# A change to a kernel

A Trainium2 kernel in raw Bass. Each change is traced through the code before it is run; then its result is given, and at the end why.

## The inputs

From the reference program:

~~~python
D_MODEL = 1024
BATCH = 1
SEQ = 512
DEPTH = 2
RET_HEADS = 4
RET_DK = 128
RET_DV = 128
RET_CHUNK = 128
ROPE_BASE = 10000.0
GDN_HEADS = 4
GDN_DK = 128
GDN_DV = 128
GDN_CHUNK = 64
SHORT_CONV = 4
RET_WIDTH = RET_HEADS * RET_DV
GDN_WIDTH = GDN_HEADS * GDN_DV
MIX0_OUT = RET_WIDTH + GDN_WIDTH
MIX0_SPLITS = (RET_HEADS * RET_DK, RET_HEADS * RET_DK, RET_WIDTH, RET_WIDTH,
               GDN_HEADS * GDN_DK, GDN_HEADS * GDN_DK, GDN_WIDTH, GDN_WIDTH,
               GDN_HEADS, GDN_HEADS)
MIX0_IN = sum(MIX0_SPLITS)
D_RNN = D_MODEL
LRU_BLOCKS = 8
LRU_BLOCK = D_RNN // LRU_BLOCKS
LRU_CONV = 4
LRU_C = 8.0
D_FF = ((8 * D_MODEL // 3 + 127) // 128) * 128
FFN_CONV = 3
EPS = 1e-6
N_EVEN = (DEPTH + 1) // 2
N_ODD = DEPTH // 2
HEAD_DIM = 64
SB_HEADS = 8
SWA_HEADS = 8
SWA_KV_HEADS = 2
WINDOW = 128
BLOCK = 128
D_FF_2 = 4 * D_MODEL
ROPE_THETA = 10000.0
NORM_EPS = 1e-6
N_BRANCHES = 2
SB_WIDTH = SB_HEADS * HEAD_DIM
SWA_Q_WIDTH = SWA_HEADS * HEAD_DIM
def setup_inputs(seed=0):
    out = dict(first_inputs(seed))
    for name, value in second_inputs(seed + 1).items():
        if name != "x":
            out[name + "_2"] = value
    return out
def setup_inputs(seed=0):
    import zlib
    import numpy as np
    out = dict(_drawn_inputs(seed))
    spreads = {}
    factors = {'gdn_out_gain': 4.845,
     'lru_b_a': 8.0,
     'lru_b_x': 8.0,
     'ffn_conv_b': 4.536,
     'mix_norm_g_2': 4.674,
     'q_norm_g_2': 8.0,
     'k_norm_g_2': 8.0,
     'sinks_2': 8.0}
    for name, (base, spread) in spreads.items():
        noise = np.random.default_rng([zlib.crc32(name.encode()), seed]).standard_normal(out[name].shape)
        drawn = base * np.exp(spread * noise) if base else spread * noise
        out[name] = __import__('jax').numpy.asarray(drawn.astype(out[name].dtype))
    for name, factor in factors.items():
        out[name] = (out[name] * factor).astype(out[name].dtype)
    return out
~~~

## The kernel

This version passes the check below. Parts that the changes do not touch are left out, as marked.

~~~python
import numpy as np
import concourse.bass as bass
import concourse.mybir as mybir
F32 = mybir.dt.float32
F32R = mybir.dt.float32r
BF16 = mybir.dt.bfloat16
ALU = mybir.AluOpType
ACT = mybir.ActivationFunctionType
AX = mybir.AxisListType
P = 128
T = 512
D = 1024
KT = D // P
TC = T // P
# ... lines 15 to 21 left out
NEG = -1e30
# ... lines 23 to 32 left out
KEY_AT = [0, T, 2 * T - P, 3 * T - 3 * P]
KEYS = 4 * T - 6 * P
LRU_ORDER = [("lru_x", m) for m in range(6)] + [("lru_ax", 0), ("lru_x", 6), ("lru_x", 7)]
LRU_ORDER += [("lru_gate", 0), ("lru_gate", 1), ("lru_ax", 1)] + [("lru_gate", m) for m in range(2, LRU_TILES)]
def vector_layout():
    cols, at = {}, 0
    for name, n in (("norm_mix", 2 * KT), ("norm_ffn", 2 * KT), ("norm_final", KT),
                    ("gdn_conv", 4 * 12), ("gdn_gain", 1), ("a_log", HEADS), ("dt_bias", HEADS),
                    ("lru_conv", 4 * 8), ("lru_conv_b", 8), ("lru_b_a", 8), ("lru_b_x", 8),
                    ("lru_lambda", 8), ("ffn_conv", 2 * 3 * 44), ("ffn_conv_b", 2 * 44),
                    ("mix_norm2", 3 * KT), ("mlp_norm2", 2 * KT), ("q_gain2", 2), ("k_gain2", 2),
                    ("sinks2", 2 * 8)):
        cols[name] = at
# ... lines 46 to 52 stand in the diff
for _n, _w in CONST_W:
    CON[_n] = (NCON, _w)
    NCON += _w
NSMALL = 3 * P
GATES_WITH = [[(0, 0)], [(0, 1)], [(1, 0)], [(1, 1), (2, 0), (2, 1), (3, 0), (3, 1)]]
FIRST_PAIR = (3, 0, 1, 2)
def between_pairs(layer, pair):
    units = [("pair", layer, pair + 1, n) for n in range(4)] if pair < 3 else []
    return units + [("merge", layer, m, gate) for m, gate in GATES_WITH[pair]]
# ... lines 62 to 74 left out
    for layer in range(LAYERS2):
        units += [("kv", layer, n) for n in range(2)]
        units += [("pair", layer, 0, n) for n in FIRST_PAIR]
        for pair in range(4):
# ... lines 79 to 109 left out
    def mark(self, *event):
        self.n += 1
        self.plan[event] = self.n
        return self.sem, 1
    def at(self, *event):
        return self.sem, self.plan.get(event, 1)
    def now(self):
        return self.sem, self.n
# ... lines 118 to 120 left out
    def mark(self):
        return self.sem, 1
    def at(self, u):
        return self.sem, u + 1
class Arena:
    def __init__(self, nc, name, base):
        self.nc, self.name, self.at = nc, name, base
    def take(self, name, shape, dt=F32):
        size = int(np.prod(shape[1:])) * (2 if dt == BF16 else 4)
        t = self.nc.alloc_sbuf_tensor_at(f"{name}_{self.name}", shape, dt, offset=self.at)
        self.at += -(-size // 32) * 32
        return t
class Kernel:
    def __init__(self, nc, plans, wstream, w_vec, w_con, xT, out):
        self.nc = nc
        self.wstream, self.w_vec, self.w_con, self.xT, self.out = wstream, w_vec, w_con, xT, out
        self.pe_done = Done(nc.alloc_semaphore("pe_done"), plans.setdefault("pe", {}))
        self.act_done = Done(nc.alloc_semaphore("act_done"), plans.setdefault("act", {}))
        self.dve_done = Done(nc.alloc_semaphore("dve_done"), plans.setdefault("dve", {}))
# ... lines 140 to 150 left out
        self.att_loaded = nc.alloc_semaphore("att_loaded")
# ... lines 152 to 154 left out
        sbuf = arena.take
# ... lines 156 to 162 left out
        self.y_hi = sbuf("y_hi", [P, KT, T], F32R)
        self.y_lo = sbuf("y_lo", [P, KT, T], F32R)
# ... lines 165 to 172 left out
        self.scale = sbuf("scale", [P, T])
        self.base = arena.at
        self.lru_g = Arena(nc, "k", gates_at).take("lru_g", [P, KT, T])
        self.bank = [nc.alloc_psum_tensor(f"bank{b}", [P, T], F32) for b in range(8)]
        self.ident, self.ones, self.halves = (self.con[:, CON[n][0]:CON[n][0] + P] for n in ("ident", "ones", "halves"))
    def vcol(self, name, i=0, n=1):
        at = VEC[name] + i
        return self.vec[:, at:at + n]
    def const(self, name):
        at, w = CON[name]
        return self.w_con[:, at:at + w]
def mixer_memory(k):
    take = Arena(k.nc, "mix", k.base).take
    k.cos128, k.sin128, k.decay = take("cos", [P, T]), take("sin", [P, T]), take("decay", [P, T])
    k.tri_le, k.levels = take("tri_le", [P, P]), take("levels", [P, LEVELS, P])
# ... lines 188 to 195 left out
    k.pj = take("pj", [P, KEYS])
# ... lines 197 to 208 left out
    take = Arena(k.nc, "lru", k.base).take
    k.lpad = [take(f"pad{j}", [P, T + 3]) for j in range(2)]
    k.xr, k.rr, k.aa = take("xr", [P, LRU_TILES, T]), take("rr", [P, LRU_TILES, T]), take("aa", [P, LRU_TILES, T])
    k.aa2, k.th = take("aa2", [P, 2, T]), take("th", [P, 2, T])
    k.ii = take("ii", [P, 2, T])
    k.c8, k.half_b = take("c8", [P, 3, LRU_TILES]), take("half_b", [P, 2, LRU_TILES])
# ... lines 215 to 221 stand in the diff
    k.gates = take("gates", [P, KEPT_GATES, 2, T])
    shared = arena.at
    k.ffn_mem[1] = ffn_memory(k, arena)
# ... lines 225 to 234 stand in the diff
    k.wvt = take("wvt", [P, TC, P])
    k.p_t, k.pT = take("p_t", [P, TC, 2 * P]), take("pT", [P, TC, 2 * P])
    k.st = take("st", [P, 5, TC])
    k.zk, k.zwk = take("zk", [P, 2, T]), take("zwk", [P, 2, T])
    arena.at = shared
    k.g_t = take("g_t", [P, 2, 2, T])
    k.m_hi, k.m_lo = take("m_hi", [P, KT, T], F32R), take("m_lo", [P, KT, T], F32R)
    arena.at = shared
    k.rel = take("rel", [P, 2, T])
def memory(k):
    k.ffn_mem = {0: ffn_memory(k, Arena(k.nc, "ffn", k.base))}
    mixer_memory(k)
    lru_memory(k)
    attention_memory(k)
class Fill:
    def __init__(self, units, piece):
        self.units, self.piece, self.at = list(units), piece, 0
# ... lines 252 to 262 left out
def interleave(*tasks):
    order = sorted((first + (last - first) * (i + 1) / n, j)
                   for j, (_, n, first, last) in enumerate(tasks) for i in range(n))
    for _, j in order:
# ... lines 267 to 292 stand in the diff
    return x[:, c * P:c * P + P]
def head_rows(half):
    return slice(half * 64, half * 64 + 64), slice(64 - half * 64, 128 - half * 64)
def by_tile(x):
    return x[:].rearrange("p (c i) -> p c i", c=TC)
def pe_program(k):
    pe, bank = k.nc.tensor, k.bank
    act_done, dve_done, unit_done, lo_done = k.act_done, k.dve_done, k.unit_done, k.lo_done
    mark = k.pe_done.mark
    emptied = {}
    def product(dst, slot, b, rh, rl, start, stop):
        wh = k.w_hi[:, slot, b * P:b * P + P]
        wl = k.w_lo[:, slot, b * P:b * P + P]
        pe.matmul(dst, wh, rh, start=start, stop=False)
        pe.matmul(dst, wh, rl, start=False, stop=False)
        return pe.matmul(dst, wl, rh, start=False, stop=stop)
# ... lines 309 to 349 left out
    def sum_squares(dst, src, stage):
        pe.wait_ge(*(k.pool_done if stage == ("ffn", 0) else dve_done).at("ssum", stage, KT - 1))
        pe.matmul(dst, k.ones, src[:], start=True, stop=True).then_inc(*mark("norm", stage))
# ... lines 353 to 376 left out
        mm = pe.transpose(ch(bank[3], c), ch(k.mrot, c), k.ident)
# ... lines 378 to 383 left out
    pe.matmul(bank[7][:, 0:HEADS * TC], k.ones, g2, start=True, stop=True).then_inc(*mark("g_sums"))
    def norm_sums(hd, which):
        src, b = (k.k_sq[:], 7) if which == "k" else (k.q_sq, 5 if hd > 0 else 3)
        pe.wait_ge(*act_done.at(which + "_sq", hd))
        pe.matmul(bank[b][:], k.ones, src, start=True, stop=True).then_inc(*mark(which + "_sum", hd))
# ... lines 389 to 393 left out
    def mixer_head(hd, fill):
# ... lines 395 to 471 left out
        for c in range(TC):
# ... lines 473 to 475 left out
            pe.matmul(bank[6][:, 0:P], ch(mk, c), k.state[:], start=True, stop=True).then_inc(*mark("ws", hd, c))
# ... lines 477 to 486 left out
            if c == 1:
                pe.wait_ge(*act_done.at("ret_sq", hd))
                pe.matmul(bank[3][:], k.ones, k.sq, start=True, stop=True).then_inc(*mark("ret_sum", hd))
            pe.wait_ge(*dve_done.at("vnew", hd, c))
            pe.matmul(bank[4][:, 0:P], ch(k.kt, c), k.vnew[:], start=True, stop=True).then_inc(*mark("kv", hd, c))
            pe.matmul(ch(bank[7], c), k.vnew[:], ch(k.dec, c), start=False, stop=True).then_inc(*mark("o", hd, c))
        fill.part(1 if following else 2)
        pe.wait_ge(*act_done.at("o_sq", hd))
        pe.matmul(bank[2][:], k.ones, k.sq, start=True, stop=True).then_inc(*mark("o_sum", hd))
# ... lines 496 to 567 left out
    pe.wait_ge(*act_done.at("scale", "lru"))
# ... lines 569 to 586 left out
    wave_by_tile([("lru_out", m) for m in range(KT)], k.y_hi, k.y_lo, "added", lambda kk: ("lru_y", kk), (0, 0))
    conv_ffn(1)
    def final_sums():
        pe.wait_ge(*dve_done.at("ssum2", "final", KT - 1))
        pe.matmul(bank[7][:], k.ones, k.ssum[:], start=True, stop=True)
        pe.matmul(bank[6][:], k.ones, k.ssum2[:], start=True, stop=True).then_inc(*mark("norm", "final"))
    def stick(layer, pair):
# ... lines 594 to 640 stand in the diff
        yield
        pe.wait_ge(*act_done.at("wq_sq", *at))
        pe.matmul(bank[6][:], k.halves, k.sq, start=True, stop=True).then_inc(*mark("wq_sum", *at))
        yield
# ... lines 645 to 648 left out
        for half in range(2):
# ... lines 650 to 654 left out
            for n in range(TC):
                s = score_view(k, n)
                if n == 0:
                    pe.matmul(s[:, 0:P], k.id_b[:], k.mask_b[:, P:2 * P], start=True, stop=True)
                    pe.matmul(s[:, P:2 * P], k.id_b[:], k.mask_b[:, 3 * P:4 * P], start=True, stop=False)
                    mm = pe.matmul(s[:, P:2 * P], k.wq[:, 0:P], k.zwk[:, half, 0:P], start=False, stop=True)
                else:
                    pe.matmul(s, k.id_b[:], k.mask_b[:, 2 * P:4 * P], start=True, stop=False)
                    mm = pe.matmul(s, k.wq[:, n * P:n * P + P], k.zwk[:, half, (n - 1) * P:(n + 1) * P],
# ... lines 664 to 687 left out
    def attention(layer):
# ... lines 689 to 694 left out
        if layer == 1:
            pe.wait_ge(*act_done.at("scale", ("att", 1)))
# ... lines 697 to 700 left out
        pe.matmul(bank[6][:], k.halves, k.sq, start=True, stop=True).then_inc(*mark("wk_sum", layer))
        first.rest()
        for pair in range(4):
            interleave(*pair_tasks(stick(layer, pair), window(layer, pair), Fill(between_pairs(layer, pair), fill_piece)))
    def merge(layer):
        for m in range(KT):
# ... lines 707 to 713 left out
            for b in range(KT):
                if m == 0:
                    pe.wait_ge(*dve_done.at("att_y", layer, b))
# ... lines 717 to 719 left out
    for layer in range(LAYERS2):
# ... lines 721 to 725 left out
        for g in range(MLP_GROUPS):
# ... lines 727 to 733 left out
            wave([("mlp_down", layer, g, m) for m in range(KT)], k.y_hi, k.y_lo, "added",
                 lambda kk: ("mlp_y", layer, g, kk))
def act_program(k):
    act, bank, vcol = k.nc.scalar, k.bank, k.vcol
    pe_done, act_done, dve_done, unit_done = k.pe_done, k.act_done, k.dve_done, k.unit_done
    hi_done, mark, now = k.hi_done, act_done.mark, act_done.now
    def w_split():
# ... lines 741 to 743 left out
        act.wait_ge(k.raw_full[u % RAW], 16 * (u // RAW + 1))
        if u >= SPLIT:
            act.wait_ge(*unit_done.at(u - SPLIT))
        act.activation(k.w_hi[:, u % SPLIT, :], k.raw[:, u % RAW, :], ACT.Copy).then_inc(*hi_done.mark())
# ... lines 748 to 753 stand in the diff
        act.activation(dst, dst, ACT.Exp, scale=-0.5).then_inc(*mark(*event))
    def norm(stage):
        ln_exp_tables()
        act.wait_ge(*pe_done.at("norm", stage))
        inverse_root(k.scale[:], bank[7][:], 1.0 / D, "scale", stage)
    def summing(stage):
        return k.pool_done if stage == ("ffn", 0) else dve_done
    def next_x(stage, m, gain, both_gains=False):
        act.activation(k.x_hi[:, m, :], k.h[:, m, :], ACT.Copy, scale=gain).then_inc(*mark("x_hi", stage, m))
# ... lines 763 to 765 left out
        if both_gains:
            if m >= 2:
                act.wait_ge(*dve_done.at("ssum2", stage, m - 1))
            act.activation(k.rstd[:] if m > 0 else k.ssum2[:], k.h[:, m, :], ACT.Square,
                           scale=vcol("norm_final", m)).then_inc(*mark("h_sq2", stage, m))
# ... lines 771 to 796 left out
    def taps(hd, j):
        dst, w0 = (k.mq, k.mk, k.mv)[j][hd % 2], hd * 4 + j * 16
# ... lines 799 to 803 left out
        act.activation(dst[:], k.mpad[j][:, 3:], ACT.Copy, scale=vcol("gdn_conv", w0 + 3)).then_inc(*mark())
        for s in range(3):
            act.activation(k.taps[s], k.mpad[j][:, s:s + T], ACT.Copy,
                           scale=vcol("gdn_conv", w0 + s)).then_inc(*mark("taps", hd, j))
# ... lines 808 to 814 left out
    act.activation(k.col["beta"][:].rearrange("p h c -> p c h"), by_tile(bank[3])[:, :, 0:HEADS],
                   ACT.Sigmoid).then_inc(*mark("beta"))
    ln_exp_tables()
    act.wait_ge(*dve_done.at("dt"))
    act.activation(k.t8[1][:], k.t8[0][:], ACT.Abs).then_inc(*mark())
    act.wait_ge(*now())
    act.activation(k.t8[1][:], k.t8[1][:], ACT.Exp, scale=-1.0).then_inc(*mark())
    act.wait_ge(*now())
    act.activation(k.t8[1][:], k.t8[1][:], ACT.Ln, bias=1.0).then_inc(*mark())
    act.activation(k.neg_a[:], vcol("a_log", 0, HEADS), ACT.Exp).then_inc(*mark("neg_a"))
# ... lines 825 to 827 left out
    act.activation(k.col["egl"][:], bank[7][:, 0:HEADS * TC].rearrange("p (h c) -> p h c", h=HEADS),
                   ACT.Exp).then_inc(*mark())
    act.activation(k.col["kscale"][:], k.col["gc"][:], ACT.Exp).then_inc(*mark())
    act.activation(k.col["tail"][:], k.col["tail"][:], ACT.Exp).then_inc(*mark("tail"))
# ... lines 832 to 839 left out
    def norm_root(hd, which):
        dst, b = (k.k_sq[:], 7) if which == "k" else (k.q_sq, 5 if hd > 0 else 3)
# ... lines 842 to 850 left out
    def mixer_head(hd, fill):
# ... lines 852 to 854 left out
        at = CON["ret_decay"][0] + hd * T
        act.dma_start(k.decay[:], k.w_con[:, at:at + T]).then_inc(k.decay_loaded, 16)
        act.wait_ge(*dve_done.at("dec_log", hd))
        act.activation(k.dec[:], k.dec[:], ACT.Exp).then_inc(*mark("dec", hd))
        act.activation(k.expg[:], bank[5][:], ACT.Exp).then_inc(*mark("expg", hd))
# ... lines 860 to 864 left out
        act.activation(k.vt_r[:], by_tile(bank[2]), ACT.Copy).then_inc(*mark("vr_t", hd))
        fill.part(share[1])
        fill.part(share[2])
        for lev in range(1, LEVELS):
            act.wait_ge(*pe_done.at("xs", hd, lev))
            act.activation(k.xs[:], bank[4][:], ACT.Copy).then_inc(*mark("xs", hd, lev))
# ... lines 871 to 881 left out
        act.activation(k.mv[hd % 2][:], bank[4][:], ACT.Copy).then_inc(*mark("us", hd))
        act.activation(k.mk[hd % 2][:], bank[5][:], ACT.Copy).then_inc(*mark("wt", hd))
        for c in range(TC):
            fill.part()
            if c == 0:
# ... lines 887 to 890 left out
                act.activation(k.mrot[:], bank[2][:], ACT.Copy).then_inc(*mark("ret", hd))
# ... lines 892 to 900 left out
        act.activation(k.y_hi[:, hd, :], k.mrot[:], ACT.Copy).then_inc(*mark("mix_y", hd))
        act.wait_ge(*dve_done.at("o", hd))
        act.activation(k.y_hi[:, hd + HEADS, :], k.mv[hd % 2][:], ACT.Copy).then_inc(*mark("mix_y", hd + HEADS))
# ... lines 904 to 913 left out
    def conv_ffn(layer, next_stage, next_gain, next_at):
        norm(("ffn", layer))
        pad, cv = k.ffn_mem[layer]
        for first, n in FF_GROUPS:
            for i in range(first, first + n):
                for j in range(2):
# ... lines 920 to 925 left out
                    act.activation(cv[j][:], pad[j][:, 2:], ACT.Identity, scale=vcol("ffn_conv", m * 3 + layer * 132 + 2),
                                   bias=vcol("ffn_conv_b", m + layer * 44)).then_inc(*mark("tap", layer, i, j))
# ... lines 928 to 931 left out
                act.activation(k.y_hi[:, i - first, :], cv[1][:], ACT.Copy).then_inc(*mark("ffn_y", layer, i))
# ... lines 933 to 936 left out
    act.activation(k.c8[:, 0, :], vcol("lru_lambda", 0, LRU_TILES), ACT.Abs).then_inc(*mark())
    act.wait_ge(*now())
    act.activation(k.c8[:, 0, :], k.c8[:, 0, :], ACT.Exp, scale=-1.0).then_inc(*mark())
    act.wait_ge(*now())
    act.activation(k.c8[:, 0, :], k.c8[:, 0, :], ACT.Ln, bias=1.0).then_inc(*mark("lam_log"))
# ... lines 942 to 944 left out
    def lru_tap(m):
        act.wait_ge(*dve_done.at("pad", UNIT["lru_x", m]))
        act.activation(k.xr[:, m, :], k.lpad[m % 2][:, 3:], ACT.Identity, scale=vcol("lru_conv", m * 4 + 3),
                       bias=vcol("lru_conv_b", m)).then_inc(*mark("lru_tap", m))
    def lru_x_hi(m):
        act.wait_ge(*dve_done.at("lru_conv", m))
        act.activation(k.y_hi[:, m, :], k.xr[:, m, :], ACT.Copy).then_inc(*mark("lru_xr", m))
    def lru_ri(half, four):
        for n in range(4 * four, 4 * four + 4):
# ... lines 954 to 958 left out
            if n % 2 == 0:
                act.activation(k.rr[:, m, :], bank[4 + n % 4][:], ACT.Tanh, scale=0.5,
                               bias=k.half_b[:, 0, m:m + 1]).then_inc(*mark("lru_ri", half * 8 + n))
            else:
                if m >= 2:
                    act.wait_ge(*dve_done.at("lru_ix", m - 2))
                act.activation(k.ii[:, m % 2, :], bank[4 + n % 4][:], ACT.Tanh, scale=0.5,
                               bias=k.half_b[:, 1, m:m + 1]).then_inc(*mark("lru_ri", half * 8 + n))
        if four == 1:
            w_split()
    def lru_decay(m):
# ... lines 970 to 972 left out
        act.activation(k.aa[:, m, :], k.rr[:, m, :], ACT.Exp, scale=k.c8[:, 1, m:m + 1],
                       bias=k.c8[:, 1, m:m + 1]).then_inc(*mark("lru_a", m))
        if m >= 2:
            act.wait_ge(*dve_done.at("lru_root", m - 2))
        act.activation(k.aa2[:, j, :], k.rr[:, m, :], ACT.Exp, scale=k.c8[:, 2, m:m + 1],
                       bias=k.c8[:, 2, m:m + 1]).then_inc(*mark())
        act.activation(k.th[:, j, :], k.rr[:, m, :], ACT.Tanh, scale=k.c8[:, 0, m:m + 1],
                       bias=k.c8[:, 0, m:m + 1]).then_inc(*mark("lru_tanh", m))
    def lru_sqrt(half):
        for m in range(half * 4, half * 4 + 4, 2):
            act.wait_ge(*dve_done.at("lru_root", m + 1))
            both = k.rr[:, m:m + 2, :]
            act.activation(both, both, ACT.Sqrt, scale=0.25).then_inc(*mark("lru_sqrt", m))
# ... lines 986 to 992 left out
    def lru_y(m):
        act.wait_ge(*dve_done.at("lru_out", m))
        act.activation(k.y_hi[:, m, :], k.xr[:, m, :], ACT.Copy).then_inc(*mark("lru_y", m))
# ... lines 996 to 1040 left out
    lru_y(4)
    lru_y(5)
    lru_gate(7)
    lru_gelu(6)
# ... lines 1045 to 1052 stand in the diff
    ln_exp_tables()
    act.wait_ge(*pe_done.at("norm", "final"))
    inverse_root(k.rstd[:], bank[7][:], 1.0 / D, "rstd", "final")
    act.wait_ge(*dve_done.at("scale_sq"))
    inverse_root(k.scale[:], k.scale[:], 1.0 / D, "scale", "final")
    def window_squares(layer, m):
        act.wait_ge(*dve_done.at("fill", UNIT["pair", layer, m, 3]))
        act.activation(k.sq, k.lands[3][:], ACT.Square).then_inc(*mark("wq_sq", layer, m))
# ... lines 1061 to 1092 stand in the diff
        at = (layer, m)
# ... lines 1094 to 1101 stand in the diff
        yield
        yield
        for half in range(2):
# ... lines 1105 to 1116 stand in the diff
            yield
            act.wait_ge(*pe_done.at("pT", *at, half))
            for b in range(2):
                act.activation(k.pT[:, 2 * b:2 * b + 2, :], bank[6 + b][:].rearrange("p (n s) -> p n s", n=2),
                               ACT.Copy).then_inc(*mark("pT", *at, half))
# ... lines 1122 to 1124 left out
            act.activation(k.wo[r, :], bank[6][r, :], ACT.Copy).then_inc(*mark("wo", *at, half))
            yield
        act.wait_ge(*now())
        act.activation(k.y_hi[:, m + 4, :], k.wo[:], ACT.Copy).then_inc(*mark("att_y", layer, m + 4))
    def attention(layer):
# ... lines 1130 to 1132 left out
        first = Fill([("pair", layer, 0, n) for n in FIRST_PAIR], fill_piece)
# ... lines 1134 to 1136 left out
        act.activation(k.wvt[:], by_tile(bank[7]), ACT.Copy).then_inc(*mark("wvt", layer))
# ... lines 1138 to 1144 left out
        for pair in range(4):
            interleave(*pair_tasks(stick(layer, pair), window(layer, pair), Fill(between_pairs(layer, pair), fill_piece)))
    def merge(layer):
        for m in range(KT):
            j = m % 2
            g = k.gates[:, m] if m < KEPT_GATES else k.g_t[:, j]
            for gate in range(2):
# ... lines 1152 to 1156 left out
                act.activation(g[:, gate, :], g[:, gate, :], ACT.Sigmoid).then_inc(*mark("gates", layer, m, gate))
# ... lines 1158 to 1160 left out
            act.activation(k.m_hi[:, m, :], g[:, 0, :], ACT.Copy).then_inc(*mark("merged_hi", layer, m))
    for layer in range(LAYERS2):
# ... lines 1163 to 1166 left out
        for g in range(MLP_GROUPS):
            for i in range(KT):
# ... lines 1169 to 1174 left out
                act.activation(k.y_hi[:, i, :], k.rel[:, j, :], ACT.Copy).then_inc(*mark("mlp_y", layer, g, i))
# ... lines 1176 to 1184 left out
def dve_program(k):
    dve, bank, vcol = k.nc.vector, k.bank, k.vcol
    pe_done, act_done, dve_done, unit_done = k.pe_done, k.act_done, k.dve_done, k.unit_done
    mark, now = dve_done.mark, dve_done.now
# ... lines 1189 to 1196 left out
    def next_x(stage, m, gain, both_gains=False):
# ... lines 1198 to 1200 left out
        if m > 0 and stage != ("ffn", 0):
# ... lines 1202 to 1204 left out
            dve.tensor_tensor(k.ssum[:], k.ssum[:], k.sq2[:, m % 2, :], ALU.add).then_inc(*mark("ssum", stage, m))
        if m > 0 and both_gains:
            dve.wait_ge(*act_done.at("h_sq2", stage, m))
            dve.tensor_tensor(k.ssum2[:], k.ssum2[:], k.rstd[:], ALU.add).then_inc(*mark("ssum2", stage, m))
    def norm(stage):
        dve.wait_ge(*act_done.at("scale", stage))
    def scaled(dst, src, *event):
        return dve.tensor_tensor(dst, src, k.scale[:], ALU.mult).then_inc(*mark(*event))
    def down(units, stage=None, gain=None, gain_at=0, both_gains=False):
        for m, name in enumerate(units):
            u = UNIT[name]
            dve.wait_ge(*unit_done.at(u))
            dve.tensor_tensor(k.h[:, m, :], k.h[:, m, :], bank[BANK[name]][:], ALU.add).then_inc(*mark("added", u))
# ... lines 1218 to 1258 left out
    for c in range(TC):
        dve.tensor_tensor(k.t8[0][:, c, :], ch(bank[3], c)[:, HEADS:2 * HEADS], vcol("dt_bias", 0, HEADS),
                          ALU.add).then_inc(*mark("dt"))
    dve.wait_ge(*act_done.at("neg_a"))
    dve.scalar_tensor_tensor(k.t8[2][:], k.t8[0][:], 0.0, k.t8[1][:], ALU.max, ALU.add).then_inc(*mark())
# ... lines 1264 to 1295 left out
    def rope(x, rot, hd):
# ... lines 1297 to 1303 left out
        dve.tensor_tensor(x[:], x[:], rot[:], ALU.add).then_inc(*mark("rope", hd))
    def mixer_head(hd, fill):
# ... lines 1306 to 1318 left out
        dve.tensor_tensor(by_tile(k.dec), by_tile(k.dec), every_tile(k.tri_le[:, None, :]), ALU.mult).then_inc(*mark())
# ... lines 1320 to 1361 left out
        for c in range(TC):
            dve.wait_ge(*act_done.at("us", hd))
            dve.wait_ge(*pe_done.at("ws", hd, c))
            dve.tensor_tensor(k.vnew[:], ch(us, c), bank[6][:, 0:P], ALU.subtract).then_inc(*mark("vnew", hd, c))
            dve.wait_ge(*pe_done.at("kv", hd, c))
            dve.scalar_tensor_tensor(k.state[:], k.state[:], k.col["egl"][:, hd, c:c + 1], bank[4][:, 0:P], ALU.mult,
                                     ALU.add).then_inc(*mark("state", hd, c + 1))
# ... lines 1369 to 1394 left out
    def mix_out_piece(n, name, at):
        m, third = divmod(n * PARTS + at, 3)
        if third == 2:
            dve.wait_ge(*(unit_done.at(UNIT[name]) if at == PARTS - 1 else pe_done.at("mix_begun", m)))
            dve.tensor_tensor(k.h[:, m, :], k.h[:, m, :], bank[m % 2][:], ALU.add).then_inc(*mark("mix_begun", m))
# ... lines 1400 to 1406 left out
    for m in range(KT):
# ... lines 1408 to 1410 left out
        dve.tensor_tensor(k.h[:, m, :], k.h[:, m, :], bank[LATE_BANK[m]][:], ALU.add).then_inc(*mark("mix_added", m))
# ... lines 1412 to 1416 left out
    def conv_ffn(layer, next_stage, next_gain, next_at):
# ... lines 1418 to 1421 left out
        for first, n in FF_GROUPS:
            for i in range(first, first + n):
                for j in range(2):
# ... lines 1425 to 1430 left out
                    for s in range(2):
                        dve.wait_ge(*now())
                        dve.scalar_tensor_tensor(cv[j][:], pad[j][:, s:s + T], vcol("ffn_conv", w0 + s), cv[j][:],
                                                 ALU.mult, ALU.add).then_inc(*mark("conv", layer, i, j))
# ... lines 1435 to 1451 left out
    dve.tensor_tensor(k.c8[:, 2, :], k.c8[:, 0, :], k.c8[:, 1, :], ALU.add).then_inc(*mark())
# ... lines 1453 to 1462 left out
    def lru_conv(m):
        dve.wait_ge(*act_done.at("lru_tap", m))
        for s in range(3):
            dve.wait_ge(*now())
            dve.scalar_tensor_tensor(k.xr[:, m, :], k.lpad[m % 2][:, s:s + T], vcol("lru_conv", m * 4 + s), k.xr[:, m, :],
                                     ALU.mult, ALU.add).then_inc(*mark("lru_conv", m))
# ... lines 1469 to 1482 left out
    def lru_scan(m):
# ... lines 1484 to 1487 left out
        dve.tensor_tensor_scan(k.xr[:, m, :], k.aa[:, m, :], k.xr[:, m, :], 0.0, ALU.mult,
                               ALU.add).then_inc(*mark("lru_scan", m))
# ... lines 1490 to 1540 left out
    lru_y(6)
    down([("lru_out", m) for m in range(KT)], ("ffn", 1), "norm_ffn", KT)
    dve.tensor_tensor(k.both_gains[:], vcol("norm_final", 0, KT), vcol("mix_norm2", 0, KT), ALU.mult).then_inc(*mark("both_gains"))
    for half in range(2):
# ... lines 1545 to 1552 stand in the diff
    dve.tensor_tensor(k.scale[:], k.rstd[:], k.rstd[:], ALU.mult).then_inc(*mark())
    dve.wait_ge(*now())
    dve.tensor_tensor(k.scale[:], k.scale[:], bank[6][:], ALU.mult).then_inc(*mark("scale_sq"))
    dve.wait_ge(*act_done.at("scale", "final"))
    dve.tensor_tensor(k.scale[:], k.scale[:], k.rstd[:], ALU.mult).then_inc(*mark("scale_final"))
# ... lines 1558 to 1562 left out
    def queries_and_keys(layer, pair):
        at = (layer, pair)
        dve.wait_ge(*dve_done.at("fill", UNIT["pair", layer, pair, 1]))
        dve.tensor_copy(k.aq[:], k.lands[0][:]).then_inc(*mark())
        for half in range(2):
            r, other = head_rows(half)
            mm = dve.tensor_copy(k.zk[r, half, :], k.lands[1][r, :])
            mm.then_inc(*(mark("qk", *at) if half else mark()))
    def stick(layer, pair):
        at = (layer, pair)
# ... lines 1573 to 1600 stand in the diff
            lo, hi = slice(a, a + 32), slice(a + 32, a + 64)
            dve.wait_ge(*now())
            dve.tensor_tensor(rot[lo, :], dst[hi, :], k.sin64[hi, :], ALU.mult).then_inc(*mark())
            dve.wait_ge(*now())
            dve.tensor_tensor(rot[hi, :], dst[lo, :], k.sin64[lo, :], ALU.mult).then_inc(*mark())
        dve.wait_ge(*now())
        dve.tensor_tensor(dst[:], dst[:], k.cos64[:], ALU.mult).then_inc(*mark())
        dve.wait_ge(*now())
        return dve.tensor_tensor(dst[:], dst[:], rot[:], ALU.add)
    def window(layer, m):
        at = (layer, m)
# ... lines 1612 to 1614 left out
        dve.scalar_tensor_tensor(k.wq[:], k.lands[3][:], vcol("q_gain2", layer), k.rstd[:], ALU.mult,
# ... lines 1616 to 1621 left out
        for half in range(2):
# ... lines 1623 to 1634 left out
            dve.tensor_tensor(k.st[:, 4, :], k.st[:, 2, :], k.st[:, 3, :], ALU.add).then_inc(*mark())
# ... lines 1636 to 1647 left out
        dve.wait_ge(*act_done.at("att_y", layer, m + 4))
        dve.tensor_tensor(k.y_lo[:, m + 4, :], k.wo[:], k.y_hi[:, m + 4, :].bitcast(F32),
                          ALU.subtract).then_inc(*mark("att_y", layer, m + 4))
    def attention(layer):
        def fill_piece(n, name, at):
# ... lines 1653 to 1655 left out
            if name[0] == "merge":
                dst, factor = k.gates[:, name[2], name[3], :], 1.0
            elif name[0] == "kv":
                dst, factor = (k.wk, k.wo)[name[2]], 1.0
            else:
                dst, factor = k.lands[name[3]], 0.125 if name[3] == 0 else 1.0
# ... lines 1662 to 1679 left out
        for half in range(2):
# ... lines 1681 to 1684 left out
        for pair in range(4):
            interleave(*pair_tasks(stick(layer, pair), window(layer, pair), Fill(between_pairs(layer, pair), fill_piece)))
    def merge(layer):
        for m in range(KT):
# ... lines 1689 to 1700 left out
            dve.tensor_tensor(g[:, 0, :], g[:, 0, :], g[:, 1, :], ALU.add).then_inc(*mark("merged", layer, m))
# ... lines 1702 to 1705 left out
    for layer in range(LAYERS2):
# ... lines 1707 to 1725 left out
def sp_program(k):
# ... lines 1727 to 1740 left out
    for dst, name in ((k.tri_le, "tri_le"), (k.cos128, "cos128"), (k.sin128, "sin128"), (k.levels, "levels")):
        sp.dma_start(dst[:], k.const(name)).then_inc(k.mix_loaded, 16)
# ... lines 1743 to 1745 left out
def pool_program(k):
    pool, pe_done, dve_done, mark, now = k.nc.gpsimd, k.pe_done, k.dve_done, k.pool_done.mark, k.pool_done.now
    def conv(hd, j, sums=range(3)):
        dst = (k.mq, k.mk, k.mv)[j][hd % 2]
        pool.wait_ge(*k.act_done.at("taps", hd, j))
        for s in sums:
            pool.wait_ge(*now())
            pool.tensor_tensor(dst[:], dst[:], k.taps[s], ALU.add).then_inc(*mark("conv", hd, j))
# ... lines 1754 to 1770 left out
    for m in range(1, KT):
# ... lines 1772 to 1774 left out
        pool.tensor_tensor(k.ssum[:], k.ssum[:], k.sq2[:, m % 2, :], ALU.add).then_inc(*mark("ssum", stage, m))
# ... lines 1776 to 1808 left out
    for layer in range(2):
# ... lines 1810 to 1819 left out
    for half in range(2):
# ... lines 1821 to 1825 left out
    for layer in range(LAYERS2):
# ... lines 1827 to 1848 left out
    return np.stack([units[name] for name in ORDER])
def pack_vectors(a):
# ... lines 1851 to 1855 left out
    def spread(x):
        return np.broadcast_to(np.asarray(x).reshape(1, -1), (P, np.asarray(x).size))
    def twice(x):
        return np.concatenate([x.T, x.T], axis=0)
    parts = [("norm_mix", cols(a["norm_mix"])), ("norm_ffn", cols(a["norm_ffn"])),
# ... lines 1861 to 1865 left out
             ("ffn_conv", np.concatenate([taps(a["ffn_conv_w"][n]) for n in range(2)], axis=1)),
# ... lines 1867 to 1869 left out
    packed = np.zeros((P, NVEC), np.float32)
    for name, x in parts:
        packed[:, VEC[name]:VEC[name] + x.shape[1]] = x
    return packed
def constants():
# ... lines 1875 to 1887 stand in the diff
    ang = (pos[:, None] * f[None, :]).astype(np.float32).astype(np.float64).T
    c["cos128"] = np.concatenate([np.cos(ang)] * 2, axis=0)
    c["sin128"] = np.concatenate([np.sin(ang), -np.sin(ang)], axis=0)
    f = (1.0 / (np.float32(10000.0) ** (np.arange(0, 64, 2, dtype=np.float32) / np.float32(64)))).astype(np.float32)
    ang = (pos[:, None] * f[None, :]).astype(np.float32).astype(np.float64).T
    c["cos64"] = np.concatenate([np.cos(ang)] * 4, axis=0)
    c["sin64"] = np.concatenate([np.sin(ang), -np.sin(ang)] * 2, axis=0)
    rel = np.arange(T)[None, :] - np.arange(P)[:, None]
    d = []
    for hd in range(HEADS):
        lg = np.log1p(-np.exp2(-5.0 - hd))
        d.append(np.where(rel >= 0, np.exp(lg * np.maximum(rel, 0)) * DK ** -0.5, 0.0))
    c["ret_decay"] = np.concatenate(d, axis=1)
    return np.concatenate([np.asarray(c[n], np.float32) for n, _ in CONST_W], axis=1)
def host_arrays(inputs):
    a = {k: np.asarray(v) for k, v in inputs.items()}
    return {
# ... lines 1905 to 1907 left out
        "xT": np.ascontiguousarray(a["x"][0].T.reshape(KT, P, T).transpose(1, 0, 2)),
# ... lines 1909 to 1919 left out
~~~

## The check

Each version is built for the chip and then run in the instruction-level simulator with its race detector on. The run must end, and the outputs must be finite and agree with the reference within bounds. A version can fail by a data race, a semaphore race, a deadlock, NaN or inf, wrong values, a read of memory that it has not written, or a refusal by the build. The simulator fills memory that was never written with NaN and refuses most reads of bytes that still belong to an earlier tile.

## Change 1, to the kernel above

~~~diff
--- before.py
+++ after.py
@@ -46,7 +46,7 @@
         at += n
     return cols, at
 VEC, NVEC = vector_layout()
-CONST_W = (("ident", P), ("ones", P), ("halves", P), ("tri_le", P), ("neg_tri", P), ("neg_ones", P),
+CONST_W = (("ident", P), ("ones", P), ("halves", P), ("tri_le", P),
            ("levels", LEVELS * P), ("sb_mask", P), ("swa_mask", 3 * P), ("cos128", T), ("sin128", T),
            ("cos64", T), ("sin64", T), ("ret_decay", HEADS * T))
 CON, NCON = {}, 0
@@ -215,7 +215,7 @@
 def attention_memory(k):
     arena = Arena(k.nc, "att", k.base)
     take = arena.take
-    k.negs = take("negs", [P, 2, P])
+    k.kept, k.zeros = take("kept", [P, T + 8]), take("zeros", [P, 8])
     k.id_b, k.mask_b = take("id_b", [P, P], BF16), take("mask_b", [P, 4 * P], BF16)
     k.cos64, k.sin64 = take("cos", [P, T]), take("sin", [P, T])
     k.both_gains = take("both_gains", [P, KT])
@@ -225,10 +225,10 @@
     k.ssum2, k.masks = take("ssum2", [P, T]), take("masks", [P, 4 * P])
     arena.at = shared
     k.lands = [take(n, [P, T]) for n in ("land_q", "land_k", "land_v", "land_w")]
-    k.aq, k.ao = [take(n, [P, T]) for n in ("q", "o")]
+    k.aq = take("q", [P, T])
     k.vt = take("vt", [P, TC, P])
-    k.e_t = take("e_t", [P, 2, T])
-    k.sp_t, k.w_t = take("sp_t", [P, KEYS]), take("w_t", [P, KEYS])
+    k.stick_w, k.keep = take("stick_w", [P, 2, T]), take("keep", [P, 2, T])
+    k.stick_wT = take("stick_wT", [P, 2, T])
     k.wq, k.wo = [take(n, [P, T]) for n in ("wq", "wo")]
     k.wk = k.wq
     k.rot = Arena(k.nc, "att", k.ssum_at).take("rot", [P, T])
@@ -267,26 +267,24 @@
         next(tasks[j][0], None)
     for steps, *_ in tasks:
         assert next(steps, None) is None
-STICK_STEPS = 1 + 2 * (2 * TC + 1) + 1 + 1
+STICK_STEPS = 1 + 2 * (2 * TC + 2) + 1 + 1
 WINDOW_STEPS = 6 + 2 * 9 + 1
-STICK_ORDER = [(half, j) for half in range(2) for j in reversed(range(TC))]
-Z_BANK_OF = {2: 0, 4: 2, 5: 1, 6: 4, 7: 3}
+STICK_ORDER = [(half, i) for half in range(2) for i in reversed(range(TC))]
 def filling(fill, parts):
     for _ in range(parts - 1):
         fill.part()
         yield
     fill.part()
 def pair_tasks(stick, window, fill):
-    return ((stick, STICK_STEPS, 0, 1), (window, WINDOW_STEPS, 0, 0.95),
+    return ((stick, STICK_STEPS, 0, 0.92), (window, WINDOW_STEPS, 0, 0.95),
             (filling(fill, len(fill.units) * PARTS), len(fill.units) * PARTS, 0.1, 1))
 def ret_scores(k, j):
     b, at = ((2, 0), (3, 0), (5, 0), (5, 2 * P))[j]
     return k.bank[b][:, at:at + T - j * P]
-def z_view(k, j):
-    b, at = [(2, 0), (3, 0), (4, 0), (3, T - P)][j]
-    return k.bank[b][:, at:at + T - j * P]
-def keys_view(x, j, skip=0):
-    return x[:, KEY_AT[j] + skip:KEY_AT[j] + T - j * P]
+def seen_keys(i):
+    return (i + 1) * P
+def z_view(k, n, i):
+    return k.bank[2 + n % 2][:, 0:seen_keys(i)]
 def score_view(k, n):
     return k.bank[6 + n // 2][:, (n % 2) * 2 * P:(n % 2) * 2 * P + 2 * P]
 def ch(x, c):
@@ -594,47 +592,43 @@
         at = (layer, pair)
         pe.wait_ge(*dve_done.at("fill", UNIT["pair", layer, pair, 2]))
         if pair > 0:
-            pe.wait_ge(*act_done.at("att_o", layer, pair - 1))
+            pe.wait_ge(*act_done.at("stick_wT", layer, pair - 1, 2 * TC - 1))
         for c in range(TC):
-            mm = pe.transpose(ch(bank[5], c), ch(k.lands[2], c), k.ident)
+            mm = pe.transpose(ch(bank[4], c), ch(k.lands[2], c), k.ident)
         mm.then_inc(*mark("v_t", *at))
         yield
-        def logits(n, half, j):
+        def logits(n, half, i):
             if n == 0:
                 pe.wait_ge(*dve_done.at("qk", *at))
-            if n in Z_BANK_OF:
-                pe.wait_ge(*act_done.at("weights", *at, Z_BANK_OF[n]))
-            pe.matmul(z_view(k, j), k.zk[:, half, j * P:j * P + P], k.aq[:, j * P:T], start=True, stop=False)
-            pe.matmul(z_view(k, j)[:, 0:P], k.id_b[:], k.mask_b[:, 0:P], start=False,
-                      stop=True).then_inc(*mark("z", *at, n))
-        def log_weights(n, half, s):
-            if s >= TC - 2:
-                pe.wait_ge(*dve_done.at("softplus", *at, n))
-            else:
-                pe.wait_ge(*dve_done.at("sums", *at, n - 1))
-            mm = pe.matmul(z_view(k, s), k.negs[:, 0, :], keys_view(k.sp_t, s), start=False, stop=s == TC - 1,
-                           skip_group_check=True)
-            if s < TC - 1:
-                mm = pe.matmul(z_view(k, s)[:, P:], k.negs[:, 1, :], keys_view(k.sp_t, s + 1), start=False, stop=True,
-                               skip_group_check=True)
-            mm.then_inc(*mark("log_w", *at, n))
-        def output(half):
+            if n >= 2:
+                pe.wait_ge(*act_done.at("stick_keep", *at, n - 2))
+            z = z_view(k, n, i)
+            pe.matmul(z, ch(k.aq, i), k.zk[:, half, 0:seen_keys(i)], start=True, stop=False)
+            pe.matmul(ch(z, i), k.id_b[:], k.mask_b[:, 0:P], start=False, stop=True).then_inc(*mark("z", *at, n))
+        def turned(n, i):
+            pe.wait_ge(*dve_done.at("stick_w", *at, n))
+            pe.wait_ge(*(act_done.at("stick_wT", *at, n - 1) if n > 0 else act_done.at("vt", *at)))
+            for s in range(i + 1):
+                mm = pe.transpose(ch(bank[4], s), ch(k.stick_w[:, n % 2], s), k.ident)
+            mm.then_inc(*mark("stick_wT", *at, n))
+        def output(n, half, i):
             r = slice(half * 64, half * 64 + 64)
-            pe.wait_ge(*act_done.at("weights", *at, half * TC + TC - 1))
-            for s in range(TC):
-                mm = pe.matmul(bank[5][r, s * P:T], k.vt[:, s, r], keys_view(k.w_t, s), start=s == 0,
-                               stop=s == TC - 1)
-            return mm
-        for n in range(2 * TC + 1):
+            if n == 0 and pair > 0:
+                pe.wait_ge(*dve_done.at("att_y", layer, pair - 1))
+            pe.wait_ge(*act_done.at("stick_wT", *at, n))
+            for s in range(i + 1):
+                mm = pe.matmul(bank[5][r, i * P:i * P + P], k.vt[:, s, r], ch(k.stick_wT[:, n % 2], s), start=s == 0,
+                               stop=s == i)
+            mm.then_inc(*mark("att_o", *at, n))
+        for n in range(2 * TC + 2):
             if n < 2 * TC:
                 logits(n, *STICK_ORDER[n])
             yield
-            if n == TC + 1:
-                output(0)
-            if n:
-                log_weights(n - 1, *STICK_ORDER[n - 1])
-            yield
-        output(1).then_inc(*mark("att_o", *at))
+            if n >= 2:
+                output(n - 2, *STICK_ORDER[n - 2])
+            if 1 <= n <= 2 * TC:
+                turned(n - 1, STICK_ORDER[n - 1][1])
+            yield
         yield
     def window(layer, m):
         at = (layer, m)
@@ -748,6 +742,8 @@
         k.next_hi += 1
     def ln_exp_tables():
         act.preload_act_table_set("natural_log_exp_and_others")
+    def sigmoid_tables():
+        act.preload_act_table_set("sigmoid_and_others")
     def inverse_root(dst, src, scale, *event):
         act.activation(dst, src, ACT.Ln, scale=scale, bias=k.eps_col[:]).then_inc(*mark())
         act.wait_ge(*now())
@@ -1045,8 +1041,7 @@
     lru_y(6)
     lru_y(7)
     down([("lru_out", m) for m in range(KT)], ("ffn", 1), "norm_ffn", KT)
-    for dst, name in ((k.negs[:, 0, :], "neg_tri"), (k.negs[:, 1, :], "neg_ones"), (k.masks[:, 0:P], "sb_mask"),
-                      (k.masks[:, P:4 * P], "swa_mask"), (k.cos64[:], "cos64"), (k.sin64[:], "sin64")):
+    for dst, name in ((k.masks[:, 0:P], "sb_mask"), (k.masks[:, P:4 * P], "swa_mask"), (k.cos64[:], "cos64"), (k.sin64[:], "sin64")):
         act.dma_start(dst, k.const(name)).then_inc(k.att_loaded, 16)
     act.wait_ge(*dve_done.at("both_gains"))
     conv_ffn(1, "final", "norm_final", 0)
@@ -1061,32 +1056,30 @@
     def stick(layer, pair):
         at = (layer, pair)
         act.wait_ge(*pe_done.at("v_t", *at))
-        act.activation(k.vt[:], by_tile(bank[5]), ACT.Copy).then_inc(*mark("vt", *at))
-        yield
-        for n in range(2 * TC + 1):
+        act.activation(k.vt[:], by_tile(bank[4]), ACT.Copy).then_inc(*mark("vt", *at))
+        yield
+        for n in range(2 * TC + 2):
             if n < 2 * TC:
-                half, j = STICK_ORDER[n]
-                e = k.e_t[:, n % 2, 0:T - j * P]
+                half, i = STICK_ORDER[n]
                 act.wait_ge(*pe_done.at("z", *at, n))
                 if n >= 2:
-                    act.wait_ge(*dve_done.at("softplus", *at, n - 2))
-                act.activation(e, z_view(k, j), ACT.Abs).then_inc(*mark())
-                act.wait_ge(*now())
-                act.activation(e, e, ACT.Exp, scale=-1.0).then_inc(*mark())
-                act.wait_ge(*now())
-                act.activation(e, e, ACT.Ln, bias=1.0).then_inc(*mark("e", *at, n))
-            yield
-            if n:
-                half, s = STICK_ORDER[n - 1]
-                act.wait_ge(*pe_done.at("log_w", *at, n - 1))
-                act.activation(keys_view(k.w_t, s), z_view(k, s),
-                               ACT.Exp).then_inc(*mark("weights", *at, n - 1))
-            yield
-        act.wait_ge(*pe_done.at("att_o", *at))
-        act.activation(k.ao[:], bank[5][:], ACT.Copy).then_inc(*mark("att_o", *at))
-        yield
-        act.wait_ge(*now())
-        act.activation(k.y_hi[:, pair, :], k.ao[:], ACT.Copy).then_inc(*mark("att_y", layer, pair))
+                    act.wait_ge(*pe_done.at("stick_wT", *at, n - 2))
+                z = z_view(k, n, i)
+                act.activation(k.keep[:, n % 2, 0:seen_keys(i)], z, ACT.Sigmoid, scale=-1.0).then_inc(*mark())
+                act.activation(k.stick_w[:, n % 2, 0:seen_keys(i)], z,
+                               ACT.Sigmoid).then_inc(*mark("stick_keep", *at, n))
+            yield
+            if 1 <= n <= 2 * TC:
+                half, i = STICK_ORDER[n - 1]
+                act.wait_ge(*pe_done.at("stick_wT", *at, n - 1))
+                if n >= 3:
+                    act.wait_ge(*pe_done.at("att_o", *at, n - 3))
+                act.activation(k.stick_wT[:, (n - 1) % 2, 0:seen_keys(i)], bank[4][:, 0:seen_keys(i)],
+                               ACT.Copy).then_inc(*mark("stick_wT", *at, n - 1))
+            yield
+        act.wait_ge(*pe_done.at("att_o", *at, 2 * TC - 1))
+        act.activation(k.y_hi[:, pair, :], bank[5][:], ACT.Copy).then_inc(*mark("att_y", layer, pair))
+        yield
         if pair < 3:
             window_squares(layer, pair + 1)
     def window(layer, m):
@@ -1094,8 +1087,10 @@
         yield
         if m == 0:
             act.wait_ge(*dve_done.at("wk", layer))
+        ln_exp_tables()
         act.wait_ge(*pe_done.at("wq_sum", *at))
         inverse_root(k.rstd[:], bank[6][:], 1.0 / 64, "wq_root", *at)
+        sigmoid_tables()
         yield
         yield
         yield
@@ -1105,12 +1100,15 @@
             r = slice(half * 64, half * 64 + 64)
             yield
             yield
+            ln_exp_tables()
             act.wait_ge(*dve_done.at("max", *at, half))
             for n in range(TC):
                 act.activation(k.p_t[:, n, :], score_view(k, n), ACT.Exp, bias=k.st[:, 1, n:n + 1],
                                accum_out=k.st[:, 2, n:n + 1]).then_inc(*mark())
             act.activation(k.st[:, 3, :], k.st[:, 1, :], ACT.Exp,
                            bias=vcol("sinks2", layer * 8 + m + half * 4)).then_inc(*mark("exps", *at, half))
+            if half == 0:
+                sigmoid_tables()
             yield
             yield
             yield
@@ -1545,8 +1543,10 @@
         r, other = head_rows(half)
         dve.memset(k.zk[other, half, :], 0.0).then_inc(*mark())
         dve.memset(k.zwk[other, half, :], 0.0).then_inc(*mark())
+    dve.memset(k.zeros[:], 0.0).then_inc(*mark())
+    dve.memset(k.kept[:, T:], 1.0).then_inc(*mark())
     conv_ffn(1, "final", "norm_final", 0)
-    dve.wait_ge(k.att_loaded, 96)
+    dve.wait_ge(k.att_loaded, 64)
     dve.tensor_copy(k.id_b[:], k.ident).then_inc(*mark())
     dve.tensor_copy(k.mask_b[:], k.masks[:]).then_inc(*mark())
     dve.wait_ge(*act_done.at("rstd", "final"))
@@ -1573,28 +1573,24 @@
         if pair == 0:
             queries_and_keys(layer, 0)
         yield
-        for n in range(2 * TC + 1):
+        for n in range(2 * TC + 2):
             if n < 2 * TC:
-                half, j = STICK_ORDER[n]
-                dve.wait_ge(*act_done.at("e", *at, n))
-                if n >= 2:
-                    dve.wait_ge(*pe_done.at("log_w", *at, n - 2))
-                dve.scalar_tensor_tensor(keys_view(k.sp_t, j), z_view(k, j), 0.0, k.e_t[:, n % 2, 0:T - j * P], ALU.max,
-                                         ALU.add).then_inc(*mark("softplus", *at, n))
-            yield
-            if n:
-                half, s = STICK_ORDER[n - 1]
-                if 0 < s < TC - 1:
-                    dve.wait_ge(*pe_done.at("log_w", *at, n - 1))
-                    dve.wait_ge(*now())
-                    dve.tensor_tensor(keys_view(k.sp_t, s, P), keys_view(k.sp_t, s, P), keys_view(k.sp_t, s + 1),
-                                      ALU.add).then_inc(*mark("sums", *at, n - 1))
+                half, i = STICK_ORDER[n]
+                w, keep = k.stick_w[:, n % 2, 0:seen_keys(i)], k.keep[:, n % 2, 0:seen_keys(i)]
+                dve.wait_ge(*act_done.at("stick_keep", *at, n))
+                dve.wait_ge(*now())
+                dve.tensor_tensor_scan(k.kept[:, T - seen_keys(i):T][:, ::-1], keep[:, ::-1],
+                                       k.zeros[:, 0:1].to_broadcast([P, seen_keys(i)]), 1.0, ALU.mult,
+                                       ALU.add).then_inc(*mark())
+                dve.wait_ge(*now())
+                dve.tensor_tensor(w, w, k.kept[:, T - seen_keys(i) + 1:T + 1], ALU.mult).then_inc(*mark("stick_w", *at, n))
+            yield
             if n == 2 * TC and pair < 3:
                 queries_and_keys(layer, pair + 1)
             yield
         yield
         dve.wait_ge(*act_done.at("att_y", layer, pair))
-        dve.tensor_tensor(k.y_lo[:, pair, :], k.ao[:], k.y_hi[:, pair, :].bitcast(F32),
+        dve.tensor_tensor(k.y_lo[:, pair, :], bank[5][:], k.y_hi[:, pair, :].bitcast(F32),
                           ALU.subtract).then_inc(*mark("att_y", layer, pair))
     def rope(dst, rot):
         for a in range(0, P, 64):
@@ -1875,13 +1871,13 @@
     r = np.arange(P)
     j, i = r[:, None], r[None, :]
     c = {"ident": np.eye(P), "ones": np.ones((P, P)), "halves": (j // 64 == i // 64),
-         "tri_le": j <= i, "neg_tri": -1.0 * (j >= i), "neg_ones": -np.ones((P, P))}
+         "tri_le": j <= i}
     lev = []
     for n in range(LEVELS):
         s = 1 << n
         lev.append((j // (2 * s) == i // (2 * s)) & (j % (2 * s) < s) & (i % (2 * s) >= s))
     c["levels"] = np.concatenate(lev, axis=1)
-    c["sb_mask"] = np.where(j < i, 0.0, NEG)
+    c["sb_mask"] = np.where(i < j, 0.0, NEG)
     c["swa_mask"] = np.concatenate([np.full((P, P), NEG), np.where(i > j, 0.0, NEG), np.where(i <= j, 0.0, NEG)], axis=1)
     pos = np.arange(T, dtype=np.float32)
     f = (np.float32(10000.0) ** (-np.arange(64, dtype=np.float32) / np.float32(64))).astype(np.float32)
~~~

### Trace

1. Hunks in order.
 - CONST_W loses `neg_tri`, `neg_ones`.
 - `negs` gives way to `kept` [P,520] and `zeros` [P,8]. `ao`, `e_t`, `sp_t`, `w_t` give way to `stick_w`, `keep`, `stick_wT`, each [P,2,512].
 - STICK_STEPS becomes 23 and the stick span ends at 0.92. `z_view` uses banks 2 and 3.
 - PE: v transposes move to bank 4, logits become query-major, weights are transposed in bank 4, outputs go to bank 5.
 - ACT: `sigmoid_tables`, four constant DMAs, two Sigmoids per block, y_hi straight from bank 5, table switches in `window`.
 - DVE: two memsets, `att_loaded` 64, a reversed scan and a product, y_lo from bank 5.
 - `sb_mask` is transposed.

2. Do the step counts hold? PE yields 1 + 20 + 1 = 22 times and its 23rd `next` ends it. ACT yields 1 + 20 + 1, with `window_squares` in the 23rd. DVE yields 1 + 20 + 1, with the y_lo subtraction in the 23rd. STICK_STEPS = 1 + 2*10 + 2 = 23, so the assertion holds.

3. Is the arithmetic right? `pe.matmul(z, ch(k.aq, i), k.zk[:, half, 0:seen_keys(i)]...)` gives rows = queries of block i and columns = keys 0 to (i+1)*128. At n=0, i=3 there are 512 columns, exactly one bank. The mask lands on `ch(z, i)`, the last block, and is 0 where key < query, which fits the new orientation. A masked z near -1e30 gives w=0 and keep=1, both finite.
 The scan runs from the highest key down with initial 1.0, so kept[T-seen+s] is the product of keep over keys >= s. The product reads kept[T-seen+s+1]; for the last key that is kept[T]=1.0. That is sigmoid(z) times the later keeps. The old form was exp(z minus the softplus sum including its own key), the same quantity.

4. Is every read element written? For i=0 the scan writes kept[384:512] and the product reads 385..512. Column 512 comes from `dve.memset(k.kept[:, T:], 1.0)`, and no scan reaches it. `zeros` is memset. Both lie before `shared`, so later overlays do not cover them.

5. Scan operands: one input is a reversed slice, the other a step-0 broadcast, and the output is reversed, all in SBUF from partition 0. Op order mult, add matches the LRU scan. The Trainium skill allows unit step -1 as an access pattern. Both inputs start in one quadrant, so the VectorE hang between quadrants does not arise. Whether the Python slice accepts `::-1` is builder behaviour that the printed lines do not show.

6. Buffer reuse by hand. n=0: stick_w[0], keep[0]. n=2: ACT waits for PE `stick_wT` 0, which follows the transposes of stick_w[0]. Those waited for DVE `stick_w` 0, which came after the scan of keep[0]. Both WARs are ordered.
 Last trip, n=7: ACT waits for PE stick_wT 5. In the next pair, n=0 and 1 have no wait, but ACT has already passed PE stick_wT 7 and att_o 7.
 `kept`: each scan sits behind `dve.wait_ge(*now())`, which covers the previous product. A second same-engine wait stands before the product, where the order is needed, since DRAIN does not make a same-engine read-after-write safe.

7. stick_wT in SBUF: the copy for block m has n=m+1 and, from m=2, waits for PE att_o m-2. m=0,1 of a new pair follow ACT's att_o 7 wait. `vt` is rewritten only after that wait too.

8. Bank 4: turned(0) waits for ACT `vt`, turned(m) for the ACT copy m-1, and v_t of the next pair for ACT stick_wT 7. For pair 0, v_t waits for the fill of unit 2, last in FIRST_PAIR, so preceding first-pair fills have drained.
 Banks 2/3: logits n waits for stick_keep n-2, the last of the two reads. For a new pair, `qk` was marked after DVE waited for stick_keep 7.

9. Bank 5: each (half, i) group finishes before the next `start=True`. By the Trainium skill's PSUM page, `first_mm` clears bits over the bank and written quadrants, not data, so completed columns survive. Halves occupy rows 0:64 and 64:128, and eight blocks cover the bank. ACT copies after att_o 7, DVE subtracts after ACT att_y, and the next pair's output(0) waits for DVE att_y. With ACT and DVE ordered, no bank conflict appears. The subtraction has one PSUM input.
 Merge's bank choices are left out, so they give no fault to count.

10. Deadlock? PE trip n: logits waits for ACT trip n-2; output(n-2) waits for the ACT copy in trip n-1; turned(n-1) waits for the DVE product of trip n-1, which needs only ACT's keep n-1. That keep needs PE turned(n-3), issued in trip n-2. At n=9 only output(7) remains. Every edge points back.

11. Does compressing to 0.92 put own-queue waits ahead of their marks? `queries_and_keys(pair+1)` is segment 19, at 0.92*19/23 = 0.76. Pairs 0..2 have five fill units, so unit 1 ends at 0.1+0.9*2/5 = 0.46. ACT's `window_squares` at 0.92 waits for unit 3, at 0.82. Both come earlier. aq and zk are overwritten after stick_keep 7, hence after z 7.
 The square now precedes the window's end at 0.95. In the printed lines of `stick` and `window`, `k.sq` is read only for wq_sum near the window's start, so there is no clash.

12. Could a Sigmoid run with the ln/exp set active? The last stick Sigmoid is segment 16, at 0.64. The half-1 exponentials are segment 18 of 25, at 0.684, so the missing switch falls after it. The next pair's first Sigmoid, at 0.08, comes behind the window's `sigmoid_tables` at 0.076, and the skill's ScalarE page says a back-end pass places a load before every activation that needs one. Such a load costs time only.

13. Constants: four DMAs give 64, matching the wait. cos64 and sin64 shift by (528-256)*4 = 1088 bytes over old LRU tiles, already consumed before the final down. After `shared`, the attention part shrinks by 4096-3072 = 1024 floats, so its top falls; merge's 10240 floats stay below its 11796. zk begins about 9748 floats in, well beyond the likely FFN pads, though the FFN sizes are unseen.

14. Removed events: ACT att_o, `weights`, `e`, `softplus`, `sums`, `log_w`. Printed waits on them are all gone. Left-out lines cannot be checked.

15. Weighing: no fault found. The riskiest new access is DVE reading bank 5 after ACT while PE heads for the next pair; `pe.wait_ge(*dve_done.at("att_y", layer, pair - 1))` closes it. Residual risk lies in the reversed slice and unseen lines. The forecast is a pass.

Verdict before the run: it passes the check (chance of passing: 85 in 100).

### Result

The version read memory that it had not written, or went out of bounds.

~~~text
RuntimeError: Attempt to read data for sbuf tensor zk_att_155 (id: 112) accessed memory that's potentially conflicting with
  - m_lo_att_159 (line 130, 
~~~

## Trying a fix

The message, cut after `line 130,`, refuses a read of `zk_att_155` on bytes `m_lo_att_159` took. Counted in floats from `shared`, `take` now ends `wo` at 7168, `wvt` at 7680, `pT` at 9728 and padded `st` at 9752, so `zk` covers 9752 to 10776. `g_t` and `m_hi` end at 6144; `m_lo` covers 6144 to 10240. The overlap is 488 floats. Each pair rewrites only half of `zk`'s rows; `dve.memset(k.zk[other, half, :], 0.0)` runs once. Layer 0's merge destroys those zeros before layer 1's `logits` read them. The smaller `stick_w`, `keep` and `stick_wT` lowered `zk` from 10776; step 13 took that shrinkage as harmless. Persistent tiles must lie past `m_lo`. Allocating both after it ties that to the layout; `zwk` was already clear.

~~~diff
--- before.py
+++ after.py
@@ -236,8 +236,8 @@
     k.p_t, k.pT = take("p_t", [P, TC, 2 * P]), take("pT", [P, TC, 2 * P])
     k.st = take("st", [P, 5, TC])
-    k.zk, k.zwk = take("zk", [P, 2, T]), take("zwk", [P, 2, T])
     arena.at = shared
     k.g_t = take("g_t", [P, 2, 2, T])
     k.m_hi, k.m_lo = take("m_hi", [P, KT, T], F32R), take("m_lo", [P, KT, T], F32R)
+    k.zk, k.zwk = take("zk", [P, 2, T]), take("zwk", [P, 2, T])
     arena.at = shared
     k.rel = take("rel", [P, 2, T])
~~~

`zk` now covers 10240 to 11264 floats past `shared` and `zwk` ends at 12288. The other attention tiles stop at 9752 and `m_lo` at 10240, so the zeros survive the merge. Before the change `zwk` ended at 12824; `shared` rose by 272, so the absolute top is still 264 floats lower. `zk` likely still touches old LRU tiles, consumed before the final `down`. Wrong values or a fault in layer 1 remain possible; a pass is likely. Chance of passing: 84 in 100.

The patched version passed the check.

The pass confirms that the move ends the refused read and that no second fault showed; the patched version was not run on a chip. It cures the fault, adds no waits and keeps all of change 1 except 488 of the 752 floats by which that change had lowered the arena's absolute top. "Persistent tiles must lie past `m_lo`" is too strong: room before `shared`, where `zeros` lies, would also keep them. Only the zeros of half 0 were hit. The remark about old LRU tiles rests partly on left-out lines. So does the write of `m_lo` in `merge`, though the message shows that `m_lo` took those bytes.

## Why change 1 failed

The rule comes from the allocation code: a tile that must keep its contents may not share bytes with one written in between. Before the change the larger tiles ahead kept `zk` above `m_lo`, by 536 floats. A chip would be harmed (not run): in half 0, layer 1's logits matmul would add the other head's queries times leftover merge values.

The trace in hindsight. Step 13 went wrong with the answer on its page: "merge's 10240 floats stay below its 11796" and "zk begins about 9748 floats in". It compared merge with the top of the attention part, and `zk` only with the FFN pads. Set beside each other, 9748 and 10240 show the overlap. The memsets of `zk[other, ...]`, printed as context right above the new memsets, showed that its data outlives merge.

The step's figures also skip the padding of `st`: 80 bytes become 96, giving 9752 and a top of 11800. Its worry over the FFN pads was fair, because `k.ffn_mem[1] = ffn_memory(k, arena)` starts at `shared` too, but no run reported it. Step 4 tested `kept` and `zeros` for overlays, but not the older persistent tiles that the change moved. Step 15's "no fault found" falls with step 13.

To carry over. When a change moves tiles in an overlaid arena, recompute the byte range of each tile that must keep its contents and compare it with every overlay written before its last read, not only the total top.
